# A change to a kernel

A Trainium2 kernel in raw Bass. Each change is traced through the code before it is run; then its result is given, and at the end why.

## The inputs

From the reference program:

~~~python
D_MODEL = 1024
BATCH = 1
SEQ = 256
DEPTH = 1
MEM_LEN = 256
MEM_HEADS = 4
MEM_HEAD_DIM = D_MODEL // MEM_HEADS
A_HEADS = 8
A_HEAD_DIM = 64
A_WIDTH = A_HEADS * A_HEAD_DIM
MOBA_BLOCK = 256
MOBA_TOPK = 3
B_HEADS = 4
B_QK_DIM = 64
B_V_DIM = 2 * B_QK_DIM
B_QK_WIDTH = B_HEADS * 2 * B_QK_DIM
B_WIDTH = B_HEADS * B_V_DIM
MIX_WIDTH = A_WIDTH + B_WIDTH
IN_WIDTH = 3 * A_WIDTH + 2 * B_QK_WIDTH + B_WIDTH
IN_SPLITS = [A_WIDTH, 2 * A_WIDTH, 3 * A_WIDTH, 3 * A_WIDTH + B_QK_WIDTH, 3 * A_WIDTH + 2 * B_QK_WIDTH]
N_ATT_HEADS = A_HEADS + B_HEADS
REL_BUCKETS = 32
REL_MAX_DIST = 128
D_FF = -(-8 * D_MODEL // (3 * 256)) * 256
Q_BLOCK = 128
EPS = 1e-6
NEG_INF = -1e30
DEPTH_2 = 2
N_A = DEPTH_2 // 2
N_B = DEPTH_2 - N_A
N_MEM = 256
HEAD_DIM = 64
RWKV_HEADS = 12
RWKV_DIM = RWKV_HEADS * HEAD_DIM
MEM_DIM = MEM_HEADS * HEAD_DIM
MIX_WIDTH_2 = RWKV_DIM + MEM_DIM
DECAY_LORA = 64
AAA_LORA = 64
MV_LORA = 32
GATE_LORA = 128
A_IN = RWKV_IN + MEM_DIM
MLA_HEADS = 12
def setup_inputs(seed=0):
    out = dict(first_inputs(seed))
    for name, value in second_inputs(seed + 1).items():
        if name != "x":
            out[name + "_2"] = value
    return out
def setup_inputs(seed=0):
    import zlib
    import numpy as np
    out = dict(_drawn_inputs(seed))
    spreads = {}
    factors = {'moba_out_g': 3.377,
     'diff_subln_g': 3.821,
     'cross_norm_g': 8.0,
     'mem_norm_g': 8.0,
     'ffn_norm_g': 3.448,
     'mem_norm_g_2': 8.0,
     'a_norm1_g_2': 2.951,
     'a_aaa_bias_2': 3.092,
     'a_lnx_g_2': 6.161,
     'a_lnx_b_2': 4.619,
     'a_norm2_g_2': 3.496,
     'kv_norm_g_2': 8.0,
     'kv_latent_g_2': 8.0,
     'b_norm1_g_2': 8.0,
     'b_q_norm_g_2': 8.0,
     'b_norm2_g_2': 4.796,
     'final_norm_g_2': 2.857}
    for name, (base, spread) in spreads.items():
        noise = np.random.default_rng([zlib.crc32(name.encode()), seed]).standard_normal(out[name].shape)
        drawn = base * np.exp(spread * noise) if base else spread * noise
        out[name] = __import__('jax').numpy.asarray(drawn.astype(out[name].dtype))
    for name, factor in factors.items():
        out[name] = (out[name] * factor).astype(out[name].dtype)
    return out
~~~

## The kernel

This version passes the check below. Parts that the changes do not touch are left out, as marked.

~~~python
import math
import numpy as np
import concourse.bass as bass
from concourse import mybir
F32 = mybir.dt.float32
F32R = mybir.dt.float32r
I32 = mybir.dt.int32
ACT = mybir.ActivationFunctionType
ALU = mybir.AluOpType
AX = mybir.AxisListType
P = 128
S = 256
# ... lines 13 to 25 left out
A_HEADS, B_HEADS, MEM_HEADS, RW_HEADS, MLA_HEADS = 8, 4, 4, 12, 12
RW = RW_HEADS * 64
RWB = RW // P
C = 64
NC = S // C
LEVELS = 5
SHB = 20
QK = 96
# ... lines 34 to 36 left out
class Signal:
    def __init__(self, nc, name, step=1, **stages):
        self.sem, self.step = nc.alloc_semaphore(name), step
        self.first, self.count, at = {}, stages, 0
        for stage, n in stages.items():
            self.first[stage] = at
            at += n
    def at(self, stage, n):
        assert 0 <= n < self.count[stage], (stage, n)
        return self.sem, self.step * (self.first[stage] + n + 1)
    def all(self, stage):
        return self.at(stage, self.count[stage] - 1)
# ... lines 49 to 51 left out
    def at(self, chain, n):
        return self.chains[chain].at("all", n)
    def all(self, chain):
        return self.chains[chain].all("all")
    def of(self, chain):
        return self.chains[chain].sem
class Steps:
    def __init__(self, nc, engine, name):
        self.engine, self.sem, self.n = engine, nc.alloc_semaphore(name), 0
# ... lines 61 to 64 left out
    def so_far(self):
        return self.sem, self.n
JOBS = {}
# ... lines 68 to 81 left out
AIN_PAIRS = (((18, 19), (20, 21)), ((6, 7), (8, 9)), ((10, 11), (12, 13)), ((0, 1), (2, 3)), ((4, 5),), ((14, 15), (16, 17)))
# ... lines 83 to 101 left out
def schedule():
    units, of = [], {}
    for name, job in JOBS.items():
        of[name] = []
        if len(job) == 2:
            gate_up, down = job
# ... lines 108 to 127 left out
SHIFTED = [b for pairs in AIN_PAIRS for pair in pairs for b in pair if b < SHB]
# ... lines 129 to 148 left out
class Kernel:
# ... lines 150 to 155 left out
    def signals(self):
        nc = self.nc
        att = ATTENTIONS
        heads = {n: a[0] * a[1] for n, a in att.items()}
# ... lines 160 to 215 left out
        self.blocks = Signal(nc, "channel_blocks_made", **{n: (3 if n[:2] == "ff" else 0 if n == "ain4" else 1)
                                                           for n in JOBS if n in RESIDUAL or n in BY_CHANNELS or n[:3] == "ain"})
# ... lines 218 to 220 left out
        self.raw_made = Signal(nc, "raw_channels", ain=11)
# ... lines 222 to 234 left out
        self.exped = Signal(nc, "exps", **heads)
# ... lines 236 to 244 left out
        self.rw_signals()
    def rw_signals(self):
        nc = self.nc
# ... lines 248 to 254 stand in the diff
        self.dve_once = Signal(nc, "dve_made", neg=1, mixcols=1, table=1, lam=3, masks=6, cols=3, scans=6, nrm=2,
                               kkn=6, kn=1, lrk=1, sf=1, r=2, rk=1, rest=2, angle=1, half=1,
                               k_turned=2, q_turned=6)
# ... lines 258 to 263 stand in the diff
        self.xt_p = ChainSignal(nc, "inverse_ts_made", both)
        self.xt_v = ChainSignal(nc, "inverse_ts_added", both)
        self.x_v = ChainSignal(nc, "inverses_turned", both)
        self.kb_p = Signal(nc, "key_rows_turned", chunk=2 * (NC - 1))
        self.kb_a = Signal(nc, "key_rows_kept", chunk=2 * (NC - 1))
        self.rhs_p = ChainSignal(nc, "rhs_made", NC)
        self.rhs_a = ChainSignal(nc, "rhs_kept", NC)
        self.av_p = Signal(nc, "rhs_of_values_made", chunk=2 * (NC - 1))
        self.u_p = ChainSignal(nc, "u_made", NC)
        self.u_a = ChainSignal(nc, "u_kept", NC)
# ... lines 274 to 289 left out
    def work(self, name, kb, shape, dtype=F32):
        size = 4 * int(np.prod(shape[1:]))
        assert kb * KB + size <= self.arena_size, (name, kb * KB + size, self.arena_size)
        return self.nc.alloc_sbuf_tensor_at(name, shape, dtype, offset=int(self.arena + kb * KB))
    def memory(self):
# ... lines 295 to 301 left out
        at = nc.sbuf_base + (-nc.sbuf_base) % 64
# ... lines 303 to 306 left out
        def in_channels(name, kb, shape):
            return nc.alloc_sbuf_tensor_at(name, shape, F32, offset=int(at + kb * KB))
# ... lines 309 to 311 left out
        self.ones, self.mean_col = self.sb("ones", [P, P]), self.sb("mean_column", [P, 2])
        self.ch_ms, self.ch_rstd = self.sb("channel_mean_squares", [P, 8, 4]), self.sb("channel_inverse_rms", [P, 8, 4])
        self.ident, self.minus_half = self.sb("ident", [P, P]), self.sb("minus_half", [P, 16])
# ... lines 315 to 318 left out
        self.masks = self.sb("chunk_masks", [P, 8, C], mybir.dt.bfloat16)
        self.head_of = self.sb("head_of", [P, RWB, RW_HEADS])
        self.same_head, self.centring = self.sb("same_head", [P, P]), self.sb("centring", [P, P])
# ... lines 322 to 329 left out
        work = self.work
# ... lines 331 to 334 left out
        self.bank = [nc.alloc_psum_tensor(f"bank{b}", [P, 512], F32)[:, :] for b in range(8)]
# ... lines 336 to 368 left out
        self.gate_up, self.head_of_t = work("gate_up", 83, [P, RW]), work("head_of_t", 87, [RW_HEADS, RW])
        self.raw = [g[:, 0:2 * S].rearrange("p (k t) -> p k t", k=2) for g in self.gains]
        self.sh, self.qmT = work("shifted", 48, [P, SHB, S]), work("memory_queries", 94, [P, 2, S])
        self.kk, self.lr = work("removal_key", 68, [P, RWB, S]), work("learning_rate", 74, [P, RWB, S])
        self.cs, self.sig = work("cumulated", 8, [P, RWB, NC, C + 1]), work("decay_sigmoid", 14.125, [P, RWB, NC, C + 1])
# ... lines 374 to 380 stand in the diff
        self.vu = work("v_and_u", 84.5, [P, NC, RW])
        self.g_places = [(h, n, work(f"chunk_products_{h}", kb, [P, n, NC, 2 * C])) for h, n, kb in ((0, 6, 68), (6, 3, 14), (9, 3, 48))]
        self.g = [g[:, i, :, :] for _, n, g in self.g_places for i in range(n)]
        self.kb = [work("key_rows_0", 54, [P, RW]), work("key_rows_1", 57, [P, RW]), in_channels("key_rows_2", 12.25, [P, RW])]
        self.xt = work("inverse_t", 8, [P, NT, RW_HEADS, C])
        self.xi = [work(f"inverse_{q}", 20.25 + 1.5 * q, [P, 6, C]) for q in range(2)]
        self.w = [work(f"step_{q}", 1.5 * q, [P, 6, C]) for q in range(2)]
        self.rhs, self.state = work("rhs", 44, [P, 2, RWB, C]), work("state", 80, [P, NC, RWB, C])
# ... lines 389 to 394 left out
        self.causal = work("causal", 0, [P, 384])
# ... lines 396 to 422 left out
    def turned_blocks(self, stage, n):
        m = TURNS[stage][n][2]
        blocks = self.bank[self.turn_bank(stage, n)][:, 0:m * P].rearrange("p (k t) -> p k t", k=m)
# ... lines 426 to 446 left out
    def attention(self, tag):
        n, step, bias = ATTENTIONS[tag]
        spans = (P, S) if bias else (S, S)
        dv = {"b": P, "c": 256}.get(tag, 64)
        return n, step, spans, (0, spans[0]), sum(spans), dv
# ... lines 452 to 478 left out
        at, w = {"a": (0, 64), "b": (512, P), "c": (0, 256), "l": (0, 64)}.get(tag, (RW, 64))
# ... lines 480 to 496 left out
    def latent_heads(self, n):
        which, pair, _ = LATENT_TURNS[n]
        return (self.k96 if which == "k" else self.q96)[:, 2 * pair:2 * pair + 2, :]
    def scale_of(self, tag):
# ... lines 501 to 506 stand in the diff
COL_OF, ROWS_LOADED = {}, 0
for _n, _w in (("a_shift_mu_2", SHB * P), ("a_decay_bias_2", RW), ("a_aaa_bias_2", RW), ("a_k_k_2", RW), ("a_k_a_2", RW),
               ("a_r_k_2", RW), ("a_lnx_g_2", RW), ("a_lnx_b_2", RW)):
    COL_OF[_n] = ROWS_LOADED
    ROWS_LOADED += _w // P
def recurrence_order():
    order = []
    for level in range(1, LEVELS + 1):
        order += [("first", 0, level), ("first", 1, level)]
        order += [("rows", 2 * level - 4, 0)] if 2 <= level < 4 else []
# ... lines 517 to 524 left out
    for level in range(1, LEVELS + 1):
# ... lines 526 to 539 left out
def tensor_program(k):
    nc, PE, bank, ident = k.nc, k.nc.tensor, k.bank, k.ident[:, :]
    def matmul(out, lhs, rhs, start, stop):
        return nc.tensor.matmul(out, lhs, rhs, start=start, stop=stop)
# ... lines 544 to 547 left out
        for sem, value in after:
# ... lines 549 to 566 left out
    def product(name, i, x, turned=None, split=None):
        u, k0, n = k.of[name][i]
        _, _, _, _, _, width, pitch = k.units[u]
        banks, first, final = JOBS[name][4], i == 0, i == len(k.of[name]) - 1
# ... lines 571 to 588 left out
    def first_pass(n, kks, p_, x, start=False, final=False):
        low, w = PASSES[p_]
        for m_ in range(4):
# ... lines 592 to 596 left out
            if final and m_ == 1:
                m.then_inc(k.blocks.sem, 1)
# ... lines 599 to 629 left out
    def channel_product(name, i, x, turned=None, split=None, between=None):
        u, k0, n = k.of[name][i]
        _, _, _, _, _, width, pitch = k.units[u]
        first, final, tiles = i == 0, i == len(k.of[name]) - 1, width // P
# ... lines 634 to 667 left out
    def heads_turned(stage, blocks, banks=(4, 5, 6, 7), freed=()):
# ... lines 669 to 677 left out
    def attention(tag, between=None, after=0):
# ... lines 679 to 925 left out
        for sem, value in freed:
# ... lines 927 to 956 left out
    def way_out(kk, blocks, first=False, final=False):
        i, at = divmod(kk, 4)
# ... lines 959 to 1049 left out
def recurrence_tensor(k, matmul, heads_turned, attention, way_part, projection):
    nc, PE, bank, ident = k.nc, k.nc.tensor, k.bank, k.ident[:, :]
    sh, ar, bk = k.sh, k.ar, k.bk
    def decays_and_rates(m_):
        for b in range(2 * m_, 2 * m_ + 2) if m_ < 3 else ():
            if b == 0:
                PE.wait_ge(k.io_lora, 64)
                PE.wait_ge(*k.r_kept.all("n1"))
                PE.wait_ge(*k.shifted.at("sh", SHIFTED.index(18)))
# ... lines 1059 to 1061 left out
            matmul(bank[4 + b % 2][:, 0:S], k.decay_up[0:64, b * P:(b + 1) * P], sh[0:64, 18, :], True,
                   True).then_inc(k.pe_once.sem, 1)
            matmul(bank[6 + b % 2][:, 0:S], k.aaa_up[64:P, b * P:(b + 1) * P], sh[64:P, 18, :], True,
                   True).then_inc(k.pe_once.sem, 1)
    def squares_and_gates(m_):
        if m_ == 0:
# ... lines 1068 to 1072 left out
            m.then_inc(k.pe_once.sem, 1)
        else:
# ... lines 1075 to 1080 left out
            m.then_inc(k.pe_once.sem, 1)
# ... lines 1082 to 1085 left out
    def norms(m_):
# ... lines 1087 to 1089 left out
        for n in range(3):
# ... lines 1091 to 1094 left out
            m.then_inc(k.pe_once.sem, 1)
    projection(4, 0, norms)
    PE.wait_ge(*k.dve_once.all("kkn"))
    def beside_m0(i):
        if i < 2:
# ... lines 1100 to 1119 stand in the diff
                m = matmul(bank[4 + (h + q) % 4][:, c * P:(c + 1) * P], bk[r0:r0 + 64, h // 2, c, :], ar[r0:r0 + 64, h // 2, c, :], c == 0,
# ... lines 1121 to 1127 stand in the diff
            q, m, h0 = n % 2, n // 2, 6 * (n % 2)
            at = LEVELS * m + level - 1
            PE.wait_ge(*k.x_v.at(f"q{q}", at))
            for j in range(6):
                for e in range(2):
                    c, side = 2 * m + e, removal_side(e)
                    mm = matmul(bank[2 * q][side, j * C:(j + 1) * C], k.g[h0 + j][side, c, 0:C], k.xi[q][side, j, :], j == 0, j == 5)
            mm.then_inc(k.w_p.of(f"q{q}"), 1)
        elif piece == "second":
            q, m, h0 = n % 2, n // 2, 6 * (n % 2)
            at = LEVELS * m + level - 1
            PE.wait_ge(*k.w_v.at(f"q{q}", at))
            for j in range(6):
                for e in range(2):
                    side = removal_side(e)
                    mm = matmul(bank[2 * q + 1][side, j * C:(j + 1) * C], k.w[q][side, j, :], k.xt[side, m, h0 + j, :], j == 0, j == 5)
            mm.then_inc(k.xt_p.of(f"q{q}"), 1)
        elif piece == "rows":
            if n == 0:
# ... lines 1147 to 1153 stand in the diff
            for i, b in enumerate(blocks):
                mm = matmul(bank[6 + n % 2][:, i * P:(i + 1) * P], sh[:, 2 * RWB + b, tok * P:(tok + 1) * P], k.centring[:, :],
# ... lines 1156 to 1162 stand in the diff
                mm.then_inc(k.kb_p.sem, 1)
        elif piece in ("values", "rhs"):
            rows = key_side(n)
            if piece == "values" or n == 0:
                if n == 0:
                    PE.wait_ge(*k.kb_a.all("chunk"))
# ... lines 1169 to 1179 left out
            else:
                PE.wait_ge(*k.av_p.at("chunk", 2 * n - 1))
                PE.wait_ge(*k.st_v.at("chunk", n - 1))
# ... lines 1183 to 1201 left out
        elif piece == "state":
            if n:
                PE.wait_ge(*k.st_v.at("chunk", n - 1))
# ... lines 1205 to 1213 left out
        elif piece == "before":
            if n == 0:
                PE.wait_ge(*k.kb_a.all("chunk"))
            elif n == 1:
                PE.wait_ge(*k.ln_a.at("chunk", 0))
# ... lines 1219 to 1221 left out
            if n:
                PE.wait_ge(*k.st_v.at("chunk", n - 1))
                for b in range(RWB):
                    for q in range(2):
                        r0 = 64 * q
# ... lines 1227 to 1232 stand in the diff
                for q in range(2):
                    h, o = 2 * b + q, bank[Y_BANK[n]][64 * q:64 * q + 64, b * C:(b + 1) * C]
                    mm = matmul(o, k.vu[:, n, h * C:(h + 1) * C], k.g[h][:, n, C:2 * C], n == 0 and b == 0, b == RWB - 1)
            mm.then_inc(k.y_p.sem, 1)
        elif piece == "memory":
            PE.wait_ge(*k.ln_a.at("chunk", 1))
            for j in range(2):
                for tok in range(NT):
                    mm = nc.tensor.transpose(bank[7][:, (2 * j + tok) * P:(2 * j + tok + 1) * P], k.xn[:, tok, RW + j * P:RW + (j + 1) * P],
                                             ident)
            mm.then_inc(k.m_p.sem, 1)
        elif piece == "variance":
            PE.wait_ge(*k.sq_a.at("chunk", n))
            if n < 2:
                PE.wait_ge(*k.t_v.at("chunk", n))
            matmul(bank[VARIANCE_BANK[n]][:, 0:RWB * C], k.same_head[:, :], k.ysq[n % 2], True,
                   True).then_inc(k.var_p.sem, 1)
        elif piece == "way":
# ... lines 1251 to 1254 left out
            else:
                way_part("aout0", 0, (1, 2, 3), (2, 3), True)
                PE.wait_ge(*k.ln_a.at("chunk", 3))
                way_part("aout1", 0, range(4), (2, 3), True)
def vector_program(k):
    nc, V, bank = k.nc, k.nc.vector, k.bank
# ... lines 1261 to 1292 left out
    def gained(stage, n, rows):
        tok, k0, m = TURNS[stage][n]
        V.wait_ge(*k.turned.at(stage, n))
        V.tensor_tensor(rows[:, k0:k0 + m, tok * P:(tok + 1) * P],
                        bank[k.turn_bank(stage, n)][:, 0:m * P].rearrange("p (k t) -> p k t", k=m),
                        k.gain_cols(stage)[:, k0:k0 + m].unsqueeze(2).to_broadcast((P, m, P)), ALU.mult).then_inc(k.x_gained.sem, 1)
# ... lines 1299 to 1326 left out
    def heads_kept(name):
        for n in range(2) if name[:2] == "in" else (1,):
            V.wait_ge(*((k.used, k.of[name][-1][0] + 1) if n else k.blocks.at(name, 0)))
            made = k.product_bank(name, n).rearrange("p (k t) -> p k t", k=2)
            if name[:2] == "in":
                V.wait_ge(*k.r_kept.all("mix"))
                heads, R = k.job_heads(name, n), k.R[:, 0:1, :].to_broadcast((P, 2, S))
                if int(name[2]) % 3 == 0:
                    heads, made, R = backwards(heads), by_tile(made), by_tile(R)
# ... lines 1336 to 1345 left out
        V.scalar_tensor_tensor(out=low[:, b, :], in0=k.x[:, b, :], scalar=k.split_gain(stage, part, b), in1=hi[:, b, :].bitcast(F32),
                               op0=ALU.mult, op1=ALU.subtract).then_inc(k.x_lo.sem, 1)
# ... lines 1348 to 1385 left out
    def attention(tag, between=None, finish=None):
# ... lines 1387 to 1504 left out
    V.tensor_reduce(out=k.lamb[:, 0:2], in_=k.lprod[:, :, :], axis=AX.X, op=ALU.add).then_inc(k.dve_once.sem, 1)
# ... lines 1506 to 1574 left out
    def feed_forward(n):
        name, stage = f"ff{n}", f"ffn{n}"
        R = k.R[:, 0:1, :].to_broadcast((P, 2, S))
# ... lines 1578 to 1614 left out
        V.scalar_tensor_tensor(out=k.x[:, b, :], in0=k.x[:, b, :], scalar=k.gain_cols("final", b), in1=k.R[:, 0, :], op0=ALU.mult,
                               op1=ALU.mult).then_inc(k.x1.sem, 1)
# ... lines 1617 to 1630 left out
        k.dve.mark(V.scalar_tensor_tensor(out=red, in0=around, scalar=-part, in1=src, op0=ALU.mult, op1=ALU.add))
# ... lines 1632 to 1660 left out
    def rotate(src, heads, stage, part=0):
# ... lines 1662 to 1675 left out
    queries = k.qr[:, :, :].rearrange("p t (h d) -> p t h d", d=QK)
# ... lines 1677 to 1745 left out
    for half in range(2):
# ... lines 1747 to 1754 left out
def recurrence_vector(k, attention, product, low_part, split):
    nc, V, bank, sh = k.nc, k.nc.vector, k.bank, k.sh
    rB, kB = sh[:, 0:RWB, :], sh[:, RWB:2 * RWB, :]
    kk, lr, cs, ar = k.kk, k.lr, k.cs, k.ar
    R = k.R[:, 1:2, :].to_broadcast((P, 2, S))
    def raw_pair(g, n):
        made = bank[JOBS[f"ain{g}"][4][n]][:, :].rearrange("p (k t) -> p k t", k=2)
        b = AIN_PAIRS[g][n][0]
        V.wait_ge(*made_by(k, g, n))
        if b >= SHB:
            V.tensor_tensor(k.qmT[:, :, :], made, R, ALU.mult).then_inc(k.raw_made.sem, 1)
            return
        at = SHIFTED.index(b)
        if at >= 4:
            V.wait_ge(*k.shifted.at("sh", at - 3))
        V.tensor_tensor(k.raw[at // 2 % 2], made, R, ALU.mult).then_inc(k.raw_made.sem, 1)
    def shift_pair(g, n):
        for b in AIN_PAIRS[g][n]:
            at = SHIFTED.index(b)
            V.wait_ge(*k.raw_made.at("ain", raw_of(g, n)))
            V.wait_ge(*k.kept.at("sh", at))
            V.scalar_tensor_tensor(out=sh[:, b, 1:S], in0=k.raw[at // 2 % 2][:, at % 2, 0:S - 1], scalar=k.col("a_shift_mu_2", b),
                                   in1=sh[:, b, 1:S], op0=ALU.mult, op1=ALU.add).then_inc(k.shifted.sem, 1)
# ... lines 1778 to 1793 left out
    V.wait_ge(*k.pool_once.at("reset", 0))
    for b in range(RWB):
        V.wait_ge(*k.act_once.at("ups", 2 * b))
        V.tensor_tensor_scan(out=cs[:, b, :, :].rearrange("p c t -> p (c t)"), data0=k.reset[:, :, :].rearrange("p c t -> p (c t)"),
                             data1=k.sig[:, b, :, :].rearrange("p c t -> p (c t)"), initial=0.0, op0=ALU.mult,
                             op1=ALU.add).then_inc(k.dve_once.sem, 1)
    product("ain3", 1)
    V.wait_ge(*k.pe_once.at("squares", 0))
    V.tensor_scalar(k.nrm[:, :], bank[7][0:RW_HEADS, 0:S], 1e-24, None, ALU.max).then_inc(k.dve_once.sem, 1)
# ... lines 1803 to 1808 left out
    for b in range(RWB):
        V.wait_ge(*k.pe_once.at("norms", b // 2))
        V.scalar_tensor_tensor(out=kk[:, b, :], in0=kB[:, b, :], scalar=k.col("a_k_k_2", b),
                               in1=bank[4 + b // 2][:, b % 2 * S:(b % 2 + 1) * S], op0=ALU.mult, op1=ALU.mult).then_inc(k.dve_once.sem, 1)
    V.wait_ge(*k.act_once.at("factor", 0))
    V.wait_ge(*k.dve_once.all("kkn"))
    V.tensor_tensor(kB, kB, k.fac[:, :, :], ALU.mult).then_inc(k.dve_once.sem, 1)
# ... lines 1816 to 1821 left out
    def of_chunks(a, half):
        return a[:, 3 * half:3 * half + 3, :].rearrange("p b (m e t) -> p (b m) e t", e=2, t=C)
    def decays(a, half, t0):
        return a[:, 3 * half:3 * half + 3, :, t0:t0 + C].rearrange("p b (m e) t -> p (b m) e t", e=2)
    def removals(half):
        return ar[:, 3 * half:3 * half + 3, :, 0:C].rearrange("p b (m e) t -> p (b m) e t", e=2)
    def queries(half):
        return ar[:, 3 * half:3 * half + 3, :, C:2 * C].rearrange("p b (m e) t -> p (b m) e t", e=2)
# ... lines 1830 to 1834 left out
    def products(half):
# ... lines 1836 to 1838 left out
        k.dve.mark(V.scalar_tensor_tensor(out=removals(half), in0=of_chunks(kk, half), scalar=-1.0, in1=decays(k.down, half, 0),
                                          op0=ALU.mult, op1=ALU.mult))
        k.dve.mark(V.tensor_tensor(additions(half), of_chunks(lr, half), decays(k.up, half, 1), ALU.mult))
        for e in range(2):
            k.dve.mark(V.tensor_tensor(keys(half, e), of_chunks(kB, half)[:, :, e, :], decays(k.up, half, 1)[:, :, e, :], ALU.mult))
    def beside_m0(i):
        if i == 0:
            products(0)
        if i == 1:
# ... lines 1848 to 1861 stand in the diff
                if b < RWB - 1:
                    k.dve.mark(r)
            r.then_inc(k.dve_once.sem, 1)
    attention("m0", beside_m0)
    split["end"] = k.total_units
    def side_columns(n):
# ... lines 1868 to 1876 stand in the diff
        for e in range(2):
            side, c = removal_side(e), 2 * m + e
            for first, n_, g in k.g_places:
                if h0 <= first < h0 + 6:
                    k.dve.mark(V.tensor_tensor(k.xt[side, m, first:first + n_, :], g[side, :, c, 0:C],
                                               k.masks[side, 2:3, :].to_broadcast((C, n_, C)), ALU.mult))
        V.wait_ge(*k.dve.so_far())
        V.tensor_tensor(k.xt[:, m, h0:h0 + 6, :], k.xt[:, m, h0:h0 + 6, :], k.unit[:, :].unsqueeze(1).to_broadcast((P, 6, C)),
# ... lines 1885 to 1889 left out
    V.wait_ge(*k.dve_once.all("r"))
    for half in range(2):
        for h in range(6 * half, 6 * half + 6):
            masked(h)
# ... lines 1894 to 1901 stand in the diff
            first_inverse(n)
        elif piece == "first":
            q, at = n % 2, LEVELS * (n // 2) + level - 1
# ... lines 1905 to 1910 stand in the diff
            xt = k.xt[:, m, h0:h0 + 6, :]
            V.tensor_tensor(xt, bank[2 * q + 1][:, 0:6 * C].rearrange("p (h t) -> p h t", h=6), xt, ALU.add).then_inc(k.xt_v.of(f"q{q}"), 1)
            if level < LEVELS:
                V.wait_ge(*k.xt_v.at(f"q{q}", at))
# ... lines 1915 to 1918 left out
        elif piece == "rest" and n == 0:
            V.wait_ge(*k.act_once.all("rk"))
            V.tensor_tensor(rest[:, :, :], rest[:, :, :], sh[:, 2 * RWB:3 * RWB, :], ALU.mult).then_inc(k.dve_once.sem, 1)
        elif piece == "rest":
            V.wait_ge(*k.act_once.all("gate"))
            V.wait_ge(*k.dve_once.at("rest", 0))
# ... lines 1925 to 1930 left out
        elif piece == "state":
            V.wait_ge(*k.st_p.at("chunk", n))
            V.tensor_tensor(k.state[:, n + 1, :, :], bank[6][:, 0:RWB * C].rearrange("p (b v) -> p b v", b=RWB),
                            k.state_factor[:, :, n:n + 1].to_broadcast((P, RWB, C)), ALU.mult).then_inc(k.st_v.sem, 1)
# ... lines 1935 to 1942 left out
        elif piece == "y":
            V.wait_ge(*k.sq_a.at("chunk", n))
# ... lines 1945 to 1947 left out
        elif piece == "scale":
            V.wait_ge(*k.rs_a.at("chunk", n))
            V.wait_ge(*k.t_v.at("chunk", n))
            V.wait_ge(*k.dve_once.all("rest"))
            tokens = slice(n * C, (n + 1) * C)
            for part, b0, b1 in out_parts(n):
                ys, rs = (x[:, b0 * C:b1 * C] for x in (k.ys[n], k.ysq[n % 2]))
                k.dve.mark(V.tensor_tensor(ys, ys, rs, ALU.mult))
                V.wait_ge(*k.dve.so_far())
                ys = ys.rearrange("p (b t) -> p b t", t=C)
                V.tensor_tensor(ys, ys, rest[:, b0:b1, tokens], ALU.add).then_inc(k.o_v.sem, 1)
        elif piece == "lows":
            tokens = slice(n * C, (n + 1) * C)
            for part, b0, b1 in out_parts(n):
                V.wait_ge(*k.o_hi.at("chunk", part))
# ... lines 1963 to 1965 left out
    V, made = k.nc.vector, k.bank[5][made_side(n, 1), 0:RWB * C].rearrange("p (b v) -> p b v", b=RWB)
# ... lines 1967 to 1974 left out
def scalar_program(k):
    nc, A, bank = k.nc, k.nc.scalar, k.bank
    split = {"n": 0, "end": k.of["aout0"][0][0]}
    def hi(n):
        while split["n"] < min(n, split["end"]):
# ... lines 1980 to 1984 left out
            A.activation(k.w_hi[:, s, :], k.w_raw[:, s, :], ACT.Copy).then_inc(k.hi_done, 1)
# ... lines 1986 to 2062 left out
    def attention(tag, between=None, finish=None):
        n, step, spans, off, total, dv = k.attention(tag)
        bias = ATTENTIONS[tag][2]
        def exponentials(heads):
            for h in heads:
                L = k.lbuf[:, h % 2, 0:total] if bias else bank[4 + h % 2][:, 0:total]
                E, stat = k.exps(tag, h), k.stats[:, h % 4, :]
                A.wait_ge(*k.maxed.at(tag, h))
                if step == 1 and h >= 2:
                    A.wait_ge(*k.e_turned.at(tag, h - 2))
                if step == 2 and h // 2 >= 2:
                    A.wait_ge(*k.e_turned.at(tag, h // 2 - 2))
                for tok in range(NT):
                    e = A.activation(E[:, off[tok]:off[tok] + spans[tok]], L[:, off[tok]:off[tok] + spans[tok]], ACT.Exp,
                                     bias=stat[:, tok:tok + 1],
                                     scale=-1.0 if bias else k.rstd_cols("cross")[:, tok:tok + 1] if tag == "c" else k.scale_of(tag),
                                     accum_out=stat[:, 2 + tok:3 + tok])
                    if tok == 0:
                        k.act.mark(e)
                e.then_inc(k.exped.sem, 1)
        for i in range(n + 2 + (finish is not None)):
            exponentials(k.in_turn(tag, i)[0])
            if 1 <= i <= n:
                A.wait_ge(*k.e_turned.at(tag, i - 1))
                if i >= 3:
                    A.wait_ge(*k.pv.at(tag, i - 3))
                at = ((i - 1) % 2) * 512
                made, kept = bank[6 + (i - 1) % 2][:, 0:total], k.ptbuf[:, at:at + total]
                if tag == "b":
                    made, kept = made.rearrange("p (c t) -> p c t", t=P)[:, :, ::-1], kept.rearrange("p (c t) -> p c t", t=P)
                A.activation(kept, made, ACT.Copy).then_inc(k.pt.sem, 1)
            exponentials(k.in_turn(tag, i)[1])
            if 2 <= i < n + 2 and step == 2:
                A.wait_ge(*k.pv.at(tag, i - 2))
                A.activation(k.head_out(tag, i - 2), bank[2 + i % 2][:, 0:NT * dv].rearrange("p (t d) -> p t d", t=NT),
                             ACT.Copy).then_inc(k.o.sem, 1)
            if finish is not None and i >= 3:
                finish(i - 3)
            if between is not None and i < n + 2:
                between(i)
# ... lines 2103 to 2142 left out
        for tile, (at, n) in enumerate(((P, P), (0, S))):
# ... lines 2144 to 2285 left out
    def latent_attention():
        _, _, spans, off, total, _ = k.attention("l")
        for i in range(MLA_HEADS + 3):
            if i < MLA_HEADS:
# ... lines 2290 to 2298 left out
                e.then_inc(k.exped.sem, 1)
            if i == 0:
                channels_hi("bmix", (0, 1))
            if 2 <= i < MLA_HEADS + 2:
# ... lines 2303 to 2307 left out
                A.activation(k.ptbuf[:, at:at + total], bank[6 + j % 2][:, 0:total], ACT.Copy).then_inc(k.pt.sem, 1)
            if (i >= 4 and i % 2 == 0) or i == MLA_HEADS + 2:
                n = i // 2 - 2
                A.wait_ge(*k.pair_made.at("l", n))
                A.activation(k.OC["bmix"][0][:, n, :], bank[2 + n % 2][:, 0:S], ACT.Copy).then_inc(k.pair_hi.sem, 1)
# ... lines 2313 to 2318 left out
    for b in range(KT):
# ... lines 2320 to 2322 left out
        A.activation(k.xg[:, b, :], k.x[:, b, :], ACT.Copy, scale=k.gain_cols("last", b)).then_inc(k.last_gained.sem, 1)
    A.wait_ge(*k.rstd_done.all("last"))
    for half in range(2):
        A.wait_ge(*k.last_turned.at("last", half))
        A.activation(k.xn[:, 1, 512 * half:512 * half + 512], bank[2 + half][:, :], ACT.Copy,
                     scale=k.rstd_cols("last")[:, 1:2]).then_inc(k.last_rows_a.sem, 1)
def recurrence_scalar(k, attention, product, hi, split):
    A, bank, sh = k.nc.scalar, k.bank, k.sh
    def keep_pair(g, n):
        A.wait_ge(*k.raw_made.at("ain", raw_of(g, n)))
        for b in AIN_PAIRS[g][n]:
            at = SHIFTED.index(b)
            A.activation(sh[:, b, :], k.raw[at // 2 % 2][:, at % 2, :], ACT.Copy, scale=k.omm[:, b:b + 1]).then_inc(k.kept.sem, 1)
    A.wait_ge(*k.pool_once.all("less"))
    keep_pair(0, 0)
    A.wait_ge(*k.shifted.at("sh", SHIFTED.index(18)))
    A.activation(sh[0:64, 18, :], sh[0:64, 18, :], ACT.Tanh).then_inc(k.act_once.sem, 1)
    A.wait_ge(*k.shifted.at("sh", SHIFTED.index(19)))
    A.activation(sh[:, 19, :], sh[:, 19, :], ACT.Sigmoid).then_inc(k.act_once.sem, 1)
# ... lines 2342 to 2345 left out
    A.wait_ge(*k.pool_once.at("sig0", 0))
    for b in range(RWB):
        A.wait_ge(*k.pe_once.at("up", 2 * b))
        A.activation(k.sig[:, b, :, 1:C + 1], bank[4 + b % 2][:, 0:S].rearrange("p (c t) -> p c t", c=NC), ACT.Sigmoid,
                     bias=k.col("a_decay_bias_2", b)).then_inc(k.act_once.sem, 1)
        A.wait_ge(*k.pe_once.at("up", 2 * b + 1))
# ... lines 2352 to 2355 left out
    A.wait_ge(*k.shifted.at("sh", SHIFTED.index(11)))
# ... lines 2357 to 2370 left out
    for n in range(3):
        A.wait_ge(*k.pe_once.at("gate", n))
        A.activation(k.gate[:, n, :, :], bank[4 + n][:, :].rearrange("p (k t) -> p k t", k=2), ACT.Copy).then_inc(k.act_once.sem, 1)
    keep_pair(3, 0)
    keep_pair(3, 1)
    A.wait_ge(*k.dve_once.all("scans"))
    A.activation(k.down[:, :, :, :], k.cs[:, :, :, :], ACT.Exp, scale=-KAPPA, bias=k.middle[:, 0:1]).then_inc(k.act_once.sem, 1)
    A.wait_ge(*k.act_once.at("e1", 0))
    A.activation(k.up[:, :, :, :], k.cs[:, :, :, :], ACT.Exp, scale=KAPPA, bias=k.middle[:, 1:2]).then_inc(k.act_once.sem, 1)
    product("ain4", 0)
# ... lines 2381 to 2394 stand in the diff
        a = A.activation(k.gated[:, b, :], k.gate[:, b // 2, b % 2, :], ACT.Copy, scale=k.col("a_lnx_g_2", b))
        if b < RWB - 1:
            k.act.mark(a)
    a.then_inc(k.act_once.sem, 1)
    for piece, n, level in recurrence_order():
        if piece == "rows":
            m, j = n // 2, n % 2
            A.wait_ge(*k.ht_turned.at("v", n))
            for e in range(2):
                rows, width = key_side(e), P * (4, 2)[j]
                A.activation(k.vu[rows, 2 * m + e, 512 * j:512 * j + width], bank[6 + j][rows, 0:width], ACT.Copy).then_inc(k.act_once.sem, 1)
        elif piece == "keys":
            for j, blocks in enumerate((4, 2)):
                A.wait_ge(*k.kb_p.at("chunk", 2 * n + j))
                A.activation(k.kb[n][:, 512 * j:512 * j + P * blocks], bank[4 + j][:, 0:P * blocks], ACT.Copy).then_inc(k.kb_a.sem, 1)
        elif piece == "rhs":
            side = removal_side(n)
            for q in range(2 if n < 2 else 1):
                A.wait_ge(*k.rhs_p.at(f"q{q}", n))
                A.activation(k.rhs[side, q, :, :], bank[4 + q][made_side(n, q), 0:RWB * C].rearrange("p (b v) -> p b v", b=RWB),
                             ACT.Copy).then_inc(k.rhs_a.of(f"q{q}"), 1)
        elif piece == "u":
            for q in range(2 if n < 2 else 1):
                A.wait_ge(*k.u_p.at(f"q{q}", n))
                A.activation(solutions(k, n, q), bank[4 + q][made_side(n, q), 0:RWB * C].rearrange("p (b v) -> p b v", b=RWB),
                             ACT.Copy).then_inc(k.u_a.of(f"q{q}"), 1)
        elif piece == "high":
            hi(k.of["aout0"][0][0] + n + 1)
        elif piece == "y":
            A.wait_ge(*k.y_p.at("chunk", n))
            if n >= 2:
                A.wait_ge(*k.o_v.at("chunk", n - 2))
            A.activation(k.ysq[n % 2], bank[Y_BANK[n]][:, 0:RWB * C], ACT.Square, scale=0.125).then_inc(k.sq_a.sem, 1)
        elif piece == "memory":
            A.wait_ge(*k.m_p.all("one"))
            A.activation(k.OC["amix"][0][:, RWB:KT, :], bank[7][:, :].rearrange("p (k t) -> p k t", k=2), ACT.Copy).then_inc(k.m_hi.sem, 1)
        elif piece == "variance":
            A.wait_ge(*k.var_p.at("chunk", n))
            A.activation(k.ysq[n % 2], bank[VARIANCE_BANK[n]][:, 0:RWB * C], ACT.Ln, bias=k.lnx_eps[:, 0:1]).then_inc(k.ln_a.sem, 1)
        elif piece == "scale":
            rs = k.ysq[n % 2]
            A.wait_ge(*k.ln_a.at("chunk", n))
# ... lines 2437 to 2439 left out
def scaled_hi(k, n):
    A = k.nc.scalar
    for part, b0, b1 in out_parts(n):
        A.wait_ge(*k.o_v.at("chunk", part))
        A.activation(k.OC["amix"][0][:, b0:b1, n * C:(n + 1) * C], k.ys[n][:, b0 * C:b1 * C].rearrange("p (b t) -> p b t", t=C),
                     ACT.Copy).then_inc(k.o_hi.sem, 1)
def gpsimd_program(k):
    nc, G, t = k.nc, k.nc.gpsimd, k.t
    def load_gain(name):
        nc.gpsimd.dma_start(k.gain_of(name), t[GAINS[name][1]].to_broadcast((P, GAINS[name][2]))).then_inc(k.io_gain[GAINS[name][0] % 2], 16)
    def power(stage, n, ms, eps, factor=None):
# ... lines 2451 to 2455 left out
        G.wait_ge(*k.pool.so_far())
# ... lines 2457 to 2466 left out
    def channel_norm(stage):
# ... lines 2468 to 2473 left out
        G.wait_ge(*k.pool.so_far())
# ... lines 2475 to 2478 left out
    def channel_norm_twice():
# ... lines 2480 to 2482 left out
        for out, in0, in1, op in ((0, 0, None, ALU.pow), (2, 0, 0, ALU.mult)):
            G.wait_ge(*k.pool.so_far())
            k.pool.mark(G.tensor_tensor(rstd[:, out:out + 2], rstd[:, in0:in0 + 2],
                                        k.minus_half[:, 0:2] if in1 is None else rstd[:, in1:in1 + 2], op))
        G.wait_ge(*k.pool.so_far())
        k.pool.mark(G.tensor_tensor(rstd[:, 2:4], rstd[:, 2:4], ms[:, 2:4], ALU.mult))
        G.wait_ge(*k.pool.so_far())
        k.pool.mark(G.tensor_scalar(rstd[:, 2:4], rstd[:, 2:4], EPS, None, ALU.add))
        G.wait_ge(*k.pool.so_far())
        k.pool.mark(G.tensor_tensor(rstd[:, 2:4], rstd[:, 2:4], k.minus_half[:, 0:2], ALU.pow))
        G.wait_ge(*k.pool.so_far())
# ... lines 2494 to 2499 left out
    G.wait_ge(*k.pool.so_far())
    G.affine_select(out=k.ident[:, :], in_=k.ident[:, :], compare_op=ALU.not_equal, fill=1.0, base=0, pattern=[[-1, P]],
                    channel_multiplier=1).then_inc(k.pool_once.sem, 1)
    G.memset(k.minus_half[:, :], -0.5).then_inc(k.pool_once.sem, 1)
    G.wait_ge(*k.pool_once.at("half", 0))
    G.memset(k.ones[:, :], 1.0).then_inc(k.pool_once.sem, 1)
    G.memset(k.mean_col[:, :], 1.0 / D).then_inc(k.pool_once.sem, 1)
# ... lines 2507 to 2510 left out
    for side in (slice(0, C), slice(C, P)):
        G.wait_ge(*k.pool.so_far())
        k.pool.mark(G.memset(k.same_head[side, side], 1.0))
        k.pool.mark(G.tensor_copy(k.unit[side, :], k.ident[side, side]))
    G.wait_ge(*k.pool.so_far())
    k.pool.mark(G.tensor_scalar(k.centring[:, :], k.same_head[:, :], -1.0 / C, None, ALU.mult))
    G.wait_ge(*k.pool.so_far())
    G.tensor_tensor(k.centring[:, :], k.centring[:, :], k.ident[:, :], ALU.add).then_inc(k.pool_once.sem, 1)
# ... lines 2519 to 2525 left out
    nc.gpsimd.dma_start(k.freq[:, :], t["inv_freq"].to_broadcast((P, 16))).then_inc(k.io_const, 16)
# ... lines 2527 to 2538 left out
    G.tensor_scalar(k.omm[:, :], k.cols[:, COL_OF["a_shift_mu_2"]:COL_OF["a_shift_mu_2"] + SHB], -1.0, 1.0, ALU.mult,
                    ALU.add).then_inc(k.pool_once.sem, 1)
    G.tensor_scalar(k.omk[:, :], k.cols[:, COL_OF["a_k_a_2"]:COL_OF["a_k_a_2"] + RWB], -1.0, 1.0, ALU.mult,
                    ALU.add).then_inc(k.pool_once.sem, 1)
# ... lines 2543 to 2556 left out
        nc.gpsimd.dma_start(dst, t[name]).then_inc(k.io_lora, 16)
    channel_norm_twice()
    G.memset(k.sig[:, :, :, 0:1], 0.0).then_inc(k.pool_once.sem, 1)
# ... lines 2560 to 2565 stand in the diff
    channel_norm("ffn1")
    channel_norm("kvb")
    k.pool.mark(G.memset(k.causal[:, :], 0.0))
    for c0, w, base in ((0, P, 0), (P, S, P)):
        G.wait_ge(*k.pool.so_far())
        z = G.affine_select(out=k.causal[:, c0:c0 + w], in_=k.causal[:, c0:c0 + w], compare_op=ALU.is_ge, fill=NEG, base=base,
                            pattern=[[-1, w]], channel_multiplier=1)
        if c0 == 0:
            k.pool.mark(z)
    z.then_inc(k.pool_once.sem, 1)
# ... lines 2576 to 2578 left out
    for tok in range(NT):
        G.tensor_copy(k.kcat[:, tok, :].rearrange("p (h d) -> p h d", d=QK)[:, :, 64:96],
                      k.ckr[:, tok, 256:288].unsqueeze(1).to_broadcast((P, MLA_HEADS, 32))).then_inc(k.pool_once.sem, 1)
    channel_norm("ffn2")
    channel_norm("last")
def sync_program(k):
# ... lines 2585 to 2592 left out
    for half in range(2):
        cols = slice(512 * half, 512 * half + 512)
        for tok, rows in enumerate((k.last_rows_v, k.last_rows_a)):
            SP.wait_ge(*rows.at("last", half))
# ... lines 2597 to 2623 left out
def triangle_masks():
    r, c = np.arange(P)[:, None], np.arange(P)[None, :]
    masks = [r < c, r <= c, r < c, r <= c, r > c]
    for level in range(7):
# ... lines 2628 to 2630 left out
    return np.stack(masks, axis=1).astype(np.float32)
def constants():
    half = 16
# ... lines 2634 to 2681 left out
~~~

## The check

Each version is built for the chip and then run in the instruction-level simulator with its race detector on. The run must end, and the outputs must be finite and agree with the reference within bounds. A version can fail by a data race, a semaphore race, a deadlock, NaN or inf, wrong values, a read of memory that it has not written, or a refusal by the build. The simulator fills memory that was never written with NaN and refuses most reads of bytes that still belong to an earlier tile.

## Change 1, to the kernel above

~~~diff
--- before.py
+++ after.py
@@ -248,7 +248,7 @@
         self.bias_made = nc.alloc_semaphore("bias_lines_made")
         self.line_kept = nc.alloc_semaphore("bias_lines_kept")
         self.pe_once = Signal(nc, "pe_products", mixcols=1, cols=1, up=12, squares=1, gate=3, norms=3, rk=3)
-        self.pool_once = Signal(nc, "pool_made", ident=1, half=1, ones=2, blocks=1, less=2, sig0=1, reset=1, causal=1, k_rot=2)
+        self.pool_once = Signal(nc, "pool_made", ident=1, half=1, ones=2, blocks=1, less=2, sig0=1, reset=1, cut=6, causal=1, k_rot=2)
         self.act_once = Signal(nc, "act_made", table=2, lam=1, tanh=2, ups=12, squares=1, factor=1, sqrt=1, gate=3, e1=1, e2=1, rk=3,
                                gated=1, v=8, sin=1, abs=1, cos=1, kcat=2)
         self.kept, self.shifted = Signal(nc, "tokens_kept", sh=SHB), Signal(nc, "tokens_shifted", sh=SHB)
@@ -258,6 +258,7 @@
         both = 2 * LEVELS
         self.g_p = Signal(nc, "chunk_products", heads=RW_HEADS)
         self.g_v = Signal(nc, "chunk_products_masked", heads=RW_HEADS)
+        self.g_a = Signal(nc, "query_products_kept", heads=RW_HEADS)
         self.xt0 = Signal(nc, "inverse_t_first", batch=4)
         self.w_p = ChainSignal(nc, "steps_made", both)
         self.w_v = ChainSignal(nc, "steps_masked", both)
@@ -374,7 +375,7 @@
         self.down, self.up = work("decay_down", 14.125, [P, RWB, NC, C + 1]), work("decay_up_exp", 8, [P, RWB, NC, C + 1])
         self.sqk, self.nrm = work("removal_key_squares", 24, [P, RWB, S]), work("inverse_norms", 21.5, [RW_HEADS, S])
         self.reset = work("chunk_starts", 20.25, [P, NC, C + 1])
-        self.fac, self.rk = work("key_factor", 30, [P, RWB, S]), in_channels("r_k", 6.125, [P, RWB, S])
+        self.fac, self.rk = work("key_factor", 30, [P, RWB, S]), work("r_k", 68, [P, RWB, S])
         self.ar, self.bk = work("a_and_r", 24, [P, RWB, NC, 2 * C]), work("b_and_k", 36, [P, RWB, NC, 2 * C])
         self.gate = self.xn[:, :, 0:RW].rearrange("p t (j s) -> p j t s", s=S)
         self.gated, self.rest = in_channels("gate_and_gain", 6.125, [P, RWB, S]), in_channels("y_rest", 0, [P, RWB, S])
@@ -501,6 +502,7 @@
         return {"c": 0.0625, "l": float(QK) ** -0.5}.get(tag, 0.125)
     def col(self, name, b):
         return self.cols[:, COL_OF[name] + b:COL_OF[name] + b + 1]
+RK_BANK = (0, 4, 5)
 Y_BANK, VARIANCE_BANK = (7, 7, 7, 6), (7, 7, 2, 3)
 ROW_NORMS = ("mix", "mem", "moba", "mem2", "lat", "qlat")
 CH_NORMS = ("cross", "ffn0", "n1", "ffn1", "kvb", "ffn2", "last")
@@ -1100,20 +1102,20 @@
             projection(5, i)
         if i == 1:
             PE.wait_ge(*k.raw_made.at("ain", 7))
+        if i == 4:
+            PE.wait_ge(*k.dve_once.at("rk", 0))
+            PE.wait_ge(*k.exped.all("m0"))
+            for n in range(3):
+                matmul(bank[RK_BANK[n]][:, :].rearrange("p (k t) -> p k t", k=2), k.same_head[:, :], k.rk[:, 2 * n:2 * n + 2, :], True,
+                       True).then_inc(k.pe_once.sem, 1)
     attention("m0", beside_m0)
     PE.wait_ge(*k.exped.all("m0"))
     PE.wait_ge(*k.pt.all("m0"))
+    PE.wait_ge(*k.dve_once.all("r"))
+    PE.wait_ge(*k.act_once.all("rk"))
     for h in range(0, RW_HEADS, 2):
-        if h in (0, 6):
-            PE.wait_ge(*k.dve_once.at("r", h // 6))
-        if h == 10:
-            PE.wait_ge(*k.dve_once.at("rk", 0))
-            PE.wait_ge(*k.raw_made.all("ain"))
-            for n in range(3):
-                matmul(bank[n][:, :].rearrange("p (k t) -> p k t", k=2), k.same_head[:, :], k.rk[:, 2 * n:2 * n + 2, :], True,
-                       True).then_inc(k.pe_once.sem, 1)
         if h >= 4:
-            PE.wait_ge(*k.g_v.at("heads", h - 3))
+            PE.wait_ge(*k.g_a.at("heads", h - 3))
         for c in range(NC):
             for q in range(2):
                 r0 = 64 * q
@@ -1121,7 +1123,7 @@
                            c == NC - 1)
                 if c == NC - 1:
                     m.then_inc(k.g_p.sem, 1)
-    PE.wait_ge(*k.act_once.all("rk"))
+    PE.wait_ge(*k.raw_made.all("ain"))
     PE.wait_ge(*k.o.all("m0"))
     for piece, n, level in recurrence_order():
         if piece == "first":
@@ -1147,7 +1149,7 @@
                 PE.wait_ge(*k.shifted.all("sh"))
                 PE.wait_ge(*k.pool_once.at("blocks", 0))
             if n < 2:
-                PE.wait_ge(*k.g_v.all("heads"))
+                PE.wait_ge(*k.g_a.all("heads"))
             else:
                 PE.wait_ge(*k.act_once.at("v", 2 * n - 3))
             tok, blocks = n // 2, ((0, 1, 2, 3), (4, 5))[n % 2]
@@ -1156,7 +1158,7 @@
                             i == 0, i == len(blocks) - 1)
             mm.then_inc(k.ht_turned.sem, 1)
         elif piece == "keys":
-            PE.wait_ge(*(k.kb_a.at("chunk", 2 * n - 1) if n else k.g_v.all("heads")))
+            PE.wait_ge(*(k.kb_a.at("chunk", 2 * n - 1) if n else k.g_a.all("heads")))
             for j, blocks in enumerate(((0, 1, 2, 3), (4, 5))):
                 for i, b in enumerate(blocks):
                     mm = nc.tensor.transpose(bank[4 + j][:, i * P:(i + 1) * P], bk[:, b, n, :], ident)
@@ -1227,6 +1229,8 @@
                         matmul(bank[Y_BANK[n]][r0:r0 + 64, b * C:(b + 1) * C], k.state[r0:r0 + 64, n, b, :], ar[r0:r0 + 64, b, n, C:2 * C],
                                b == 0, False)
         elif piece == "y":
+            if n == 0:
+                PE.wait_ge(*k.pool_once.all("cut"))
             for q in range(2):
                 PE.wait_ge(*k.u_a.at(f"q{q}", n))
             for b in range(RWB):
@@ -1848,14 +1852,10 @@
             products(1)
             V.tensor_tensor(k.state_factor[:, :, :], k.down[:, :, 0:NC - 1, C:C + 1].rearrange("p b c o -> p b (c o)"),
                             k.up[:, :, 1:NC, 0:1].rearrange("p b c o -> p b (c o)"), ALU.mult).then_inc(k.dve_once.sem, 1)
-        if i in (2, 3):
-            if i == 2:
-                V.wait_ge(*k.shifted.at("sh", SHIFTED.index(5)))
-                V.wait_ge(*k.dve.so_far())
-            V.tensor_tensor(queries(i - 2), of_chunks(rB, i - 2), decays(k.down, i - 2, 1), ALU.mult).then_inc(k.dve_once.sem, 1)
-        if i == 4:
-            raw_pair(5, 0)
-            raw_pair(5, 1)
+            V.wait_ge(*k.shifted.at("sh", SHIFTED.index(5)))
+            V.wait_ge(*k.dve.so_far())
+            for half in range(2):
+                V.tensor_tensor(queries(half), of_chunks(rB, half), decays(k.down, half, 1), ALU.mult).then_inc(k.dve_once.sem, 1)
             for b in range(RWB):
                 r = V.scalar_tensor_tensor(out=k.rk[:, b, :], in0=rB[:, b, :], scalar=k.col("a_r_k_2", b), in1=kB[:, b, :], op0=ALU.mult,
                                            op1=ALU.mult)
@@ -1868,9 +1868,10 @@
         return k.masks[:, n:n + 1, :].to_broadcast((P, 6, C))
     def masked(h):
         V.wait_ge(*k.g_p.at("heads", h))
-        V.tensor_tensor(k.g[h][:, :, :], bank[4 + h % 4][:, :].rearrange("p (c z) -> p c z", c=NC),
-                        k.masks[:, 0:2, :].rearrange("p a t -> p (a t)").unsqueeze(1).to_broadcast((P, NC, 2 * C)),
-                        ALU.mult).then_inc(k.g_v.sem, 1)
+        if h == 0:
+            V.wait_ge(*k.pe_once.all("rk"))
+        V.tensor_tensor(k.g[h][:, :, 0:C], bank[4 + h % 4][:, :].rearrange("p (c z) -> p c z", c=NC)[:, :, 0:C],
+                        k.masks[:, 0:1, :].to_broadcast((P, NC, C)), ALU.mult).then_inc(k.g_v.sem, 1)
     def first_inverse(n):
         m, h0 = n // 2, 6 * (n % 2)
         V.wait_ge(*k.g_v.at("heads", h0 + 5))
@@ -1894,8 +1895,9 @@
         first_inverse(half)
         V.wait_ge(*k.xt0.at("batch", half))
         turn(half)
-    shift_pair(5, 0)
-    shift_pair(5, 1)
+        if half == 0:
+            raw_pair(5, 0)
+            raw_pair(5, 1)
     rest = k.rest
     for piece, n, level in recurrence_order():
         if piece == "batch":
@@ -1905,6 +1907,9 @@
             V.wait_ge(*k.w_p.at(f"q{q}", at))
             V.tensor_tensor(k.w[q][:, :, :], bank[2 * q][:, 0:6 * C].rearrange("p (h t) -> p h t", h=6), side_columns(2 + level),
                             ALU.mult).then_inc(k.w_v.of(f"q{q}"), 1)
+            if (n, level) == (1, 1):
+                shift_pair(5, 0)
+                shift_pair(5, 1)
         elif piece == "second":
             q, m, h0, at = n % 2, n // 2, 6 * (n % 2), LEVELS * (n // 2) + level - 1
             V.wait_ge(*k.xt_p.at(f"q{q}", at))
@@ -2381,14 +2386,21 @@
     keep_pair(4, 0)
     product("ain5", 0)
     product("ain5", 1)
-    def beside_m0(i):
-        if i >= 4:
-            keep_pair(5, i - 4)
-    attention("m0", beside_m0)
+    def query_products(heads):
+        for h in heads:
+            A.wait_ge(*k.g_v.at("heads", h))
+            A.activation(k.g[h][:, :, C:2 * C], bank[4 + h % 4][:, :].rearrange("p (c z) -> p c z", c=NC)[:, :, C:2 * C],
+                         ACT.Copy).then_inc(k.g_a.sem, 1)
+    attention("m0")
     split["end"] = k.total_units
     for n in range(3):
         A.wait_ge(*k.pe_once.at("rk", n))
-        A.activation(k.rest[:, 2 * n:2 * n + 2, :], bank[n][:, :].rearrange("p (t s) -> p t s", t=2), ACT.Copy).then_inc(k.act_once.sem, 1)
+        A.activation(k.rest[:, 2 * n:2 * n + 2, :], bank[RK_BANK[n]][:, :].rearrange("p (t s) -> p t s", t=2),
+                     ACT.Copy).then_inc(k.act_once.sem, 1)
+    query_products(range(6))
+    keep_pair(5, 0)
+    keep_pair(5, 1)
+    query_products(range(6, RW_HEADS))
     A.wait_ge(*k.dve_once.all("r"))
     A.wait_ge(*k.act_once.all("gate"))
     for b in range(RWB):
@@ -2560,6 +2572,11 @@
     k.pool.mark(G.memset(k.reset[:, :, :], 1.0))
     G.wait_ge(*k.pool.so_far())
     G.memset(k.reset[:, :, 0:1], 0.0).then_inc(k.pool_once.sem, 1)
+    for first, n, g in k.g_places:
+        G.wait_ge(*k.g_a.at("heads", first + n - 1))
+        for side in (slice(0, C), slice(C, P)):
+            G.affine_select(out=g[side, :, :, C:2 * C], in_=g[side, :, :, C:2 * C], compare_op=ALU.is_ge, fill=0.0, base=0,
+                            pattern=[[0, n], [0, NC], [1, C]], channel_multiplier=-1).then_inc(k.pool_once.sem, 1)
     G.wait_ge(*k.o_v.all("chunk"))
     load_gain("lat")
     load_gain("q")
~~~

### Trace

**1. Hunks in order.**
- `pool_once` gains `cut=6` between `reset` and `causal`. A new `g_a` has 12 counts.
- `k.rk` moves from `in_channels` 6.125 to arena 68.
- `RK_BANK = (0, 4, 5)` is new.
- PE: the three rk matmuls move from head 10 of the chunk products to i == 4 of m0. `g_v` waits become `g_a`. The waits on `r` and `act_once` rk stand before the head loop, and the `raw_made` wait after it. Piece "y" waits for `cut`.
- DVE: queries and rk run at i == 1. `masked` writes only columns 0:C. `raw_pair(5,·)` goes after half 0, and `shift_pair(5,·)` after "first" (1,1).
- ACT: `query_products` copies columns C:2C, and `keep_pair(5,·)` sits between its two halves.
- Pool: six `affine_select` over the C:2C columns.

**2. Counts and stage order.** `cut`: three places by two sides gives 6. Pool issues reset, then cut, then causal, matching the stage order. `pe_once` rk still follows norms, which ride in `projection(4, 0, norms)`. `dve_once` runs sf, r, r, rk at i == 1, the declared order. `act_once` rk (3) still precedes gated. `g_a` gets 6 + 6 = 12 in head order, and Pool waits for heads 5, 8 and 11, the last head of each place.

**3. Does rk at 68 overlap something live?** 6·256·4 = 6144 bytes, so it covers 68 to 74. `kk` is there, last read by `removals` in `products(0)` and `products(1)`. Those instructions are marked, and `V.wait_ge(*k.dve.so_far())` precedes the rk writes. `g[0..5]` covers 68 to 80, and its first writer is `masked(0)`, behind `pe_once.all("rk")`. ACT writes `g[0]` only after `g_v` head 0, so after that wait too. Both ends are closed.

**4. `gated` and `rest`.** `gated` keeps 6.125, where rk no longer lives. ACT writes `rest` after `pe_once` rk. On PE those matmuls follow `projection(5, 0)` and `projection(5, 1)`, and matmuls complete in program order, so projection inputs in that area are finished with.

**5. Earlier queries.** `rB` needs shift 15: `SHIFTED.index(5)` is 15, waited for at i == 1. All of DVE's `beside_m0` is printed and holds no shift, so shift 15 is issued before attention. `down` (14.125) is read before `g[6..8]` (14 to 20), and `rB` (48 to 54) before `g[9..11]`. PE waits for `dve_once.all("r")` before any g product.

**6. Banks 4 and 5 at i == 4.** Scores of m0 live in `4 + h % 2`, and their last reader is the exp. `exped.all("m0")` precedes the rk matmuls, and all four heads' scores are issued by then. The first g product waits for `act_once.all("rk")`, so ACT has drained banks 4 and 5. Banks 6 and 7 are covered by `pt.all("m0")`.

**7. Bank 0 at i == 4.** Does it still hold an ain5 pair, which DVE now reads only after `masked(0)`? The bank lists are left out. The printed waits give indirect evidence. PE waits for `raw_made` 7 after `projection(5, 1)`; had projection 5 reused ain4's bank it would already need `raw_made` 8, making that wait pointless. The old rk used banks 0, 1, 2 behind `raw_made.all` but with no `o` wait, which fits ain5 in 1 and 2 and m0's outputs in 3. Bank 0 then is ain4's, read before shift 15 and hence before `dve_once` rk. This is an inference; the deciding lines are not printed, and nothing printed contradicts it.

**8. Banks of the g products.** PE at h = 4 waits for `g_a` head 1 and writes banks 4 and 5, last used by heads 0 and 1. At h = 8 it waits for head 5; at h = 10 for head 7, banks 6 and 7. ACT reads the bank only after `g_v` of that head, so DVE and ACT never share it at once. While ACT copies head h, DVE is at most on other banks, because head h + 4 needs `g_a` h first. Rows and keys (banks 6, 7, 4, 5) now wait for `g_a.all`, which implies `g_v.all`.

**9. Deadlock?** ACT runs query 0 to 5, then `keep_pair(5)`, which needs `raw_made` 9 and 10. DVE makes them after masked 0 to 5, `first_inverse(0)` and `turn(0)`; masked 0 to 5 need PE heads up to 5, which need only `g_a` 1. PE at h = 10 waits for `g_a` 7, after `keep_pair(5)`, with nothing of PE's beyond h = 8 needed. `raw_pair(5,0)` waits for shift 13 and `raw_pair(5,1)` for shift 15, both past.

**10. The moved shift.** PE "rows" 0 waits for `shifted.all`, and it is placed at level 2 after both "first" pieces. DVE shifts after "first" (1,1), which needs only PE's "first" (1,1) and `kept` 16 to 19, all earlier. The condition `(1, 1)` holds once, as the second batch uses n = 2 and 3. The `rest` product reads v blocks on the same engine; its place in the order is partly unprinted. A later `V.wait_ge(*k.xt_v.at(...))` on DVE's own increments stands in every "second" below the last level, and should cover it if one lies between.

**11. The cut's arithmetic.** The value is `-p + t >= 0`, keeping row <= column, the old `r <= c` mask. For the side 64 to 127 this needs p counted from the slice start. The Trainium skill does not say how that operand counts. The separate call per side with base 0 suits the relative reading. The pattern `[[0, n], [0, NC], [1, C]]` matches the `[64, n, 4, 64]` operand. It is SBUF fp32, allowed on Pool.

**12. Readers of the cut columns.** Piece "y" reads `k.g[h][:, n, C:2 * C]` and waits for `cut` at n == 0. "first" and `first_inverse` read only 0:C, written by DVE. Pool's in-place writes follow `g_a`, and DVE touches the other columns. Pool's earlier work does not depend on the recurrence, so "y" does not hang.

**13. Weighing.** No printed line gives a certain fault. The riskiest accesses are bank 0 (step 7) and the partition base of the cut (step 11). The riskiest printed overlap, rk under `g[0]`, is closed by `V.wait_ge(*k.pe_once.all("rk"))`. The forecast is a pass.

Verdict before the run: it passes the check (chance of passing: 79 in 100).

### Result

The version passed the check.

## Why change 1 passed

A near version failed with a data race:

~~~text
PsumBankConflict: PSUM bank conflict (core 0): Activation READ(bank4) and the earlier PE WRITE(bank4) both use PSUM bank 4, partitions 0-31, and nothing orders them: the earlier instruction is PE instruction #3923 and engine Activation is only synchronized with PE instructions through #3913.
Prior Instruction I-4489 :  PE Matmult out=[dt.float32@bank4_set+256:[[512, 128], [1, 128]]] in=[dt.float32@a_and_r_129_set+256:[[3072, 64], [1, 128]], dt.float32@b_and_k_130_set+256:[[3072, 64], [1, 128]]] start_tensor_calc=False stop_tensor_calc=False tile_size=(64, 128) tile_position=(0, 0) 
[cut]
~~~

From that version to this one:

~~~diff
--- before.py
+++ after.py
@@ -1113,7 +1113,6 @@
     PE.wait_ge(*k.pt.all("m0"))
     PE.wait_ge(*k.dve_once.all("r"))
+    PE.wait_ge(*k.act_once.all("rk"))
     for h in range(0, RW_HEADS, 2):
-        if h == 4:
-            PE.wait_ge(*k.act_once.at("rk", 1))
         if h >= 4:
             PE.wait_ge(*k.g_a.at("heads", h - 3))
@@ -1125,5 +1124,4 @@
                 if c == NC - 1:
                     m.then_inc(k.g_p.sem, 1)
-    PE.wait_ge(*k.act_once.all("rk"))
     PE.wait_ge(*k.raw_made.all("ain"))
     PE.wait_ge(*k.o.all("m0"))
~~~

It passes because PE waits until the scalar engine has copied out the moved products before reusing their banks. `RK_BANK = (0, 4, 5)` puts two of the three rk results in banks 4 and 5, and the first chunk products write `bank[4 + (h + q) % 4]`, so heads 0 and 1 land in the same two. The scalar engine reads those rk results into `k.rest`. `PE.wait_ge(*k.act_once.all("rk"))` before the head loop holds every chunk product until the three copies are done.

The near version waited at h == 4, and only for `act_once.at("rk", 1)`; its full wait came after the loop. Its message names PE writing bank4 at +256, with `a_and_r` +256 and `b_and_k` +256 and position (0, 0): that is h = 0, c = 2, q = 0, before any such wait. The Activation READ of bank4 is likely the rk copy with n = 1, since that engine was synchronized with PE only through #3913 while the write is #3923. The printed message does not show the Activation instruction itself.

The deciding rule comes from the message and the Trainium skill's page on PSUM: accesses by two engines to one bank and quadrant need an order, whatever the columns. The skill page says a chip raises `PSUM_COLLISION` there. The near version was not run on a chip.

The trace in hindsight. The forecast was right. Step 6 decided it: "The first g product waits for `act_once.all("rk")`, so ACT has drained banks 4 and 5" rests on the very wait that the near version, like the kernel before it, had only behind the loop. Step 7 rested on left-out bank lists, step 10 partly on an unprinted piece order, and step 11 left open how Pool counts partitions. The pass agrees with all three in the simulator and settles nothing about the chip. Step 13 ranked bank 0 and the cut as riskiest; the near run broke in bank 4.

To carry over. When a PE result is moved into PSUM banks that a following PE loop reuses, check that PE waits for the other engine's last read before the loop's first write to each bank, not at a later trip.
